# A change to a kernel

A Trainium2 kernel in raw Bass. Each change is traced through the code before it is run; then its result is given, and at the end why.

## The inputs

From the reference program:

~~~python
D_MODEL = 1024
BATCH = 1
SEQ = 512
DEPTH = 1
D_CONV = D_MODEL
CONV_K = 3
HEAD_DIM = 64
N_HEADS = D_MODEL // HEAD_DIM
N_KV_HEADS = 4
GROUP = N_HEADS // N_KV_HEADS
D_ATTN = N_HEADS * HEAD_DIM
D_KV = N_KV_HEADS * HEAD_DIM
WINDOW = 128
BLOCK = 128
ROPE_THETA = 10000.0
D_FF = 2816
N_MOD = 9
EPS = 1e-6
ADA_INIT = 0.5
NEG_INF = -1e30
IN_SPLITS = [D_CONV, D_CONV, D_CONV, D_ATTN, D_KV, D_KV, D_MODEL, D_MODEL]
IN_OFFSETS = [int(o) for o in np.cumsum(IN_SPLITS)[:-1]]
D_IN = int(sum(IN_SPLITS))
MIX_WIDTH = D_MODEL
NSA_WIDTH = MIX_WIDTH // 2
NSA_HEAD_DIM = 64
NSA_HEADS = NSA_WIDTH // NSA_HEAD_DIM
NSA_KV_HEADS = 2
NSA_GROUP = NSA_HEADS // NSA_KV_HEADS
NSA_KV_WIDTH = NSA_KV_HEADS * NSA_HEAD_DIM
CMP_STRIDE = 16
CMP_BLOCK = 2 * CMP_STRIDE
CMP_HIDDEN = 4 * NSA_HEAD_DIM
SEL_BLOCK = 64
N_SELECT = 16
WINDOW_2 = 512
Q_BLOCK = 128
FORCED_SCORE = 1.0e4
MLSTM_WIDTH = MIX_WIDTH - NSA_WIDTH
MLSTM_HEADS = 4
MLSTM_V_DIM = MLSTM_WIDTH // MLSTM_HEADS
def setup_inputs(seed=0):
    out = dict(first_inputs(seed))
    for name, value in second_inputs(seed + 1).items():
        if name != "x":
            out[name + "_2"] = value
    return out
def setup_inputs(seed=0):
    import zlib
    import numpy as np
    out = dict(_drawn_inputs(seed))
    spreads = {}
    factors = {'g_ffn1': 4.738,
     'sinks': 8.0,
     'g_ffn2': 4.909,
     'cmp_pos_k_2': 52.788,
     'cmp_pos_v_2': 7.582,
     'conv_b_2': 6.631,
     'mlstm_norm_2': 3.897,
     'mix_norm_post_2': 3.607,
     'xattn_norm_pre_2': 4.443,
     'mem_norm_2': 2.742,
     'xattn_norm_post_2': 13.285,
     'ffn_norm_pre_2': 11.202,
     'ffn_norm_post_2': 22.535}
    for name, (base, spread) in spreads.items():
        noise = np.random.default_rng([zlib.crc32(name.encode()), seed]).standard_normal(out[name].shape)
        drawn = base * np.exp(spread * noise) if base else spread * noise
        out[name] = __import__('jax').numpy.asarray(drawn.astype(out[name].dtype))
    for name, factor in factors.items():
        out[name] = (out[name] * factor).astype(out[name].dtype)
    return out
~~~

## The kernel

This version passes the check below. Parts that the changes do not touch are left out, as marked.

~~~python
from contextlib import ExitStack
import numpy as np
import concourse.bass as bass
from concourse import mybir
F32 = mybir.dt.float32
F32R = mybir.dt.float32r
ALU = mybir.AluOpType
ACT = mybir.ActivationFunctionType
AX = mybir.AxisListType.X
P = 128
S = 512
D = 1024
DT = D // P
# ... lines 14 to 16 left out
MEM = 256
HD = 64
# ... lines 19 to 21 left out
BLOCK = P * DT * 2 * P
# ... lines 23 to 34 left out
ADA_FIRST = 8
WARM = 3
# ... lines 37 to 57 left out
NDIST = S + P
class Joined:
    def __init__(self, first, second):
        self.first, self.second = first, second
    def __getitem__(self, at):
        rows, t, cut = at
# ... lines 64 to 66 left out
        self.sem, self.names, self.given = sem, names, 0
# ... lines 68 to 74 left out
def build(nc, ten):
    ctx = ExitStack()
    with ctx:
        def sem(name):
            return ctx.enter_context(nc.semaphore(name))
# ... lines 80 to 84 left out
        mods = sb("mods", [P, 72])
        gains = sb("gains", [P, 5, DT])
        negsink = sb("negsink", [P, 16])
        halfnorm = sb("halfnorm", [P, 4])
        c_act = sb("c_act", [P, DT])
        eps, warm = sb("eps", [P, 1]), sb("warm", [P, 1])
# ... lines 91 to 107 left out
        raw = [sb(f"raw{k}", [P, DT, 256]) for k in range(2)]
        w_hi = [sb(f"w_hi{k}", [P, DT, 256], F32R) for k in range(2)]
        with ExitStack() as s:
            ada_slots += [alloc(s, f"ada_slot{b}", [P, 2, D]) for b in (4, 5)]
        w_lo = [sb(f"w_lo{k}", [P, DT, 256], F32R) for k in range(2)]
# ... lines 113 to 121 left out
        square_pair = sb("square", [P, 2, S])
        square = [square_pair[:, k, :] for k in range(2)]
        sumsq = sb("sumsq", [P, S])
# ... lines 125 to 133 left out
        zeros = sb("zeros", [P, 256])
        ones = sb("ones", [P, P])
# ... lines 136 to 138 left out
        ps = ctx.enter_context(nc.psum_tensor("ps", [P, 8, S], F32))
# ... lines 140 to 143 left out
        with ExitStack() as s:
            selector = alloc(s, "selector", [97, NDIST])
            rel = alloc(s, "rel", [97, 8])
            relb = alloc(s, "relb", [97, 8, P])
            biasrow = [alloc(s, f"biasrow{h}", [P, NDIST]) for h in range(8)]
        with ExitStack() as s:
            hid_hi, hid_lo = alloc(s, "hid_hi", [P, 8, S], F32R), alloc(s, "hid_lo", [P, 8, S], F32R)
            y = alloc(s, "y", [P, DT, S])
            with ExitStack() as t:
# ... lines 153 to 155 left out
                ada_acc = [alloc(t, f"ada_acc{k}", [P, D]) for k in range(2)]
# ... lines 157 to 255 left out
        scratch = nc.dram_tensor("bias_rows", (8, P, NDIST), F32, kind="Internal").ap()
# ... lines 257 to 270 left out
        ada_first_in = [sem(f"ada_first_in{b}") for b in range(ADA_FIRST)]
        sel_in, rel_in, mem_in = sem("sel_in"), sem("rel_in"), sem("mem_in")
        raw_in = [sem("raw_in0"), sem("raw_in1")]
        split_hi, split_lo = sem("split_hi"), sem("split_lo")
        block_done, block_used = sem("block_done"), sem("block_used")
        half_done, half_used = sem("half_done"), sem("half_used")
# ... lines 277 to 282 stand in the diff
        sq_ready, sumsq_step = sem("sq_ready"), sem("sumsq_step")
        ms_ready, root_ready = sem("ms_ready"), sem("root_ready")
        rinv_ready, rstd_ready = sem("rinv_ready"), sem("rstd_ready")
        normed_ready, act32_ready, act_ready = sem("normed_ready"), sem("act32_ready"), sem("act_ready")
# ... lines 287 to 295 left out
        relb_ready, brow_sum, brow_copied = sem("relb_ready"), sem("brow_sum"), sem("brow_copied")
# ... lines 297 to 399 left out
        def turned_to(g, rows, width):
# ... lines 401 to 404 left out
            bank = 4 + g % 2 if items[g][0] == "local" else 4
            return ps[0:rows, bank, :].rearrange("p (a n) -> p a n", a=2)[:, :, 0:width]
        HALF = S // 2
# ... lines 408 to 411 left out
        def quad(k, row, column):
            bank = (2 * k, 2 * k + 1, 4 + 2 * k, 5 + 2 * k)[row]
            return ps[:, bank, HALF * column:HALF * column + HALF]
        def quad_row(k, row):
            bank = (2 * k, 2 * k + 1, 4 + 2 * k, 5 + 2 * k)[row]
# ... lines 417 to 443 left out
        def _(sp):
            def load(p, k, stored=None):
                at = 2 * p + k if stored is None else stored
                src = ten["weights"][bass.ds(at * BLOCK, BLOCK)]
                sp.dma_start(raw[k][:].rearrange("p t n -> p (t n)"),
                             src.rearrange("(p n) -> p n", p=P)).then_inc(raw_in[k], 16)
            def next_load(p, k, stored=None):
                sp.wait_ge(split_lo, 2 * p + k - 1)
                load(p, k, stored)
            def load_ada(b, k):
                src = ten["ada"][bass.ds(b * BLOCK, BLOCK)]
                sp.dma_start(ada_raw[k][:].rearrange("p t n -> p (t n)"),
                             src.rearrange("(p n) -> p n", p=P)).then_inc(ada_in[k], 16)
            def next_ada(b, k):
                sp.wait_ge(ada_step, 2 * b - 2)
                load_ada(b, k)
            def load_first(b):
                sp.dma_start(ada_slots[b][:].rearrange("p u n -> p (u n)"),
                             ten["ada"][b * BLOCK:(b + 1) * BLOCK].rearrange("(p n) -> p n", p=P)) \
                    .then_inc(ada_first_in[b], 16)
            for u in range(2):
                sp.dma_start(rel[64 * u:64 * u + 32, :], ten["rel"]).then_inc(rel_in, 16)
            sp.dma_start(selector[64:97, :], ten["selector"]).then_inc(sel_in, 16)
            sp.dma_start(x[:], ten["x"]).then_inc(x_in, 16)
            load_first(0)
            load_first(1)
            sp.dma_start(ident, ten["consts"][:, 0:P]).then_inc(ident_in, 16)
            for b in range(2, ADA_FIRST):
                load_first(b)
            load(0, 0)
            load(0, 1)
            sp.wait_ge(brow_copied, 8)
# ... lines 476 to 481 stand in the diff
            next_ada(ADA_FIRST + 2, 0)
            sp.dma_start(consts[:, P:], ten["consts"][:, P:]).then_inc(consts_in, 16)
            for e, name in enumerate(("w2k", "w2v")):
                sp.dma_start(w2[:, e], ten[name].rearrange("(i p) n -> p i n", p=P)).then_inc(w2_in, 16)
            late = (ADA_BLOCKS - ADA_FIRST) // 2
            with sp.Fori(2, late) as p:
                for k in range(2):
                    next_load(p, k)
                    next_ada(2 * p + k + ADA_FIRST - 1, 1 - k)
# ... lines 491 to 502 left out
            sp.wait_ge(x_kept, 16)
            sp.wait_ge(block_done, done(SEVEN[-1]))
            sp.dma_start(x[:, 0:6, :].rearrange("p t n -> p (t n)"), kept).then_inc(x_back, 16)
            for k in range(2):
                next_load(NB // 2 - 1, k)
            for i, (h, m, n) in enumerate(TAIL_OUT):
                sp.wait_ge(x_ready, 3 * DT + i + 1)
                sp.dma_start(ten["out"][:, m:m + n, token_half(h)],
                             x[:, m:m + n, token_half(h)]).then_inc(y_out, 16)
            sp.wait_ge(y_out, 16 * len(TAIL_OUT))
        @block.tensor
        def _(pe):
            norms, halves = [0], [0]
            def mm(out, lhsT, rhs, start=True, stop=True):
                return nc.tensor.matmul(out, lhsT, rhs, start=start, stop=stop)
            def mm3(out, a_hi, a_lo, b_hi, b_lo, start=True, stop=True):
                mm(out, a_hi, b_hi, start, False)
                mm(out, a_hi, b_lo, False, False)
# ... lines 521 to 531 stand in the diff
                        pe.wait_ge(ready[0], ready[1] + t + 1)
                    for u in range(2):
                        hi, lo = sources[u]
                        cut = slice(u * P, u * P + P)
                        out = ps[:, 2 * k + u, 0:n]
                        mm(out, w_hi[k][:, t, cut], hi[:, t, 0:n], t == 0, False)
                        mm(out, w_hi[k][:, t, cut], lo[:, t, 0:n], False, False)
                        last = mm(out, w_lo[k][:, t, cut], hi[:, t, 0:n], False, t == tiles - 1)
                last.then_inc(block_done, 1)
            def block_by_halves(b, offset):
                k = b % 2
                for t in range(DT):
                    if t == 0:
                        pe.wait_ge(early_lo, 1)
                        pe.wait_ge(block_used, b + 1 - offset)
                    if t == 4:
                        pe.wait_ge(split_lo, b + 1)
# ... lines 549 to 555 left out
            def seven_products(p, k, idx, offset):
# ... lines 557 to 579 left out
                pe.wait_ge(block_used, b + 1 - offset)
# ... lines 581 to 583 left out
                pe.wait_ge(t_low, 4 * idx - 1)
# ... lines 585 to 587 left out
                pe.wait_ge(t_low, 4 * idx)
                product(quad(k, 0, 1), weight(0, up), tokens(0, late)).then_inc(block_done, 1)
            def last_block(b, hi, lo, tiles=DT, offset=0, begin=None):
                k = b % 2
                pe.wait_ge(split_lo, b + 1)
# ... lines 593 to 607 left out
            def block_tm(p, k, hi, lo, tokens=NT, offset=0, between=None):
                b = 2 * p + k
                pe.wait_ge(split_lo, b + 1)
                pe.wait_ge(block_used, b + 1 - offset)
                for i in range(tokens):
                    if between is not None and i == tokens // 2:
                        between()
                    out = ps[:, 2 * k + i // 2, (i % 2) * 256:(i % 2) * 256 + 256]
                    cut = slice(i * P, i * P + P)
                    for t in range(DT):
                        mm(out, hi[:, t, cut], w_hi[k][:, t, :], t == 0, False)
                        mm(out, lo[:, t, cut], w_hi[k][:, t, :], False, False)
                        last = mm(out, hi[:, t, cut], w_lo[k][:, t, :], False, t == DT - 1)
                last.then_inc(block_done, 1)
# ... lines 622 to 630 stand in the diff
                              stop and i == blocks - 1)
                return last
            def begin_stats(blocks=NT):
                mm(ps[:, 4, 0:blocks], zeros[:, 0:P], ones[:, 0:blocks], True, False)
                pe.wait_ge(sumsq_step, 5 * (norms[0] + 1))
                add_columns(sumsq, blocks)
            def begin_stats_alone():
                nn = norms[0]
                mm(ps[:, 4, 0:NT], zeros[:, 0:P], ones[:, 0:NT], True, False)
                for t in range(6):
                    pe.wait_ge(sq_ready, DT * nn + t + 1)
                    last = add_columns(square[t % 2] if t else sumsq)
                    if t:
                        last.then_inc(sumsq_step, 1)
            def end_sums(blocks=NT, dense=False):
                nn = norms[0]
                pe.wait_ge(sq_ready, DT * nn + DT - 1)
                add_columns(square[0], blocks)
                stream(6 * dense)
                pe.wait_ge(sq_ready, DT * nn + DT)
                add_columns(square[1], blocks, stop=True).then_inc(ms_ready, 1)
# ... lines 652 to 665 left out
            def begin_two_stats():
                mm(ps[:, 4, 0:2 * NT], zeros[:, 0:P], ones[:, 0:2 * NT], True, False)
                pe.wait_ge(sumsq_step, 5 * (norms[0] + 1))
# ... lines 669 to 691 left out
            def begin_three_stats(part):
# ... lines 693 to 702 left out
                for i in range(NT):
                    at = e * NT + i
                    mm(ps[:, 4, at:at + 1], sums[:, i * P:i * P + P], ones[:, 0:1], False, False)
            def three_stats():
                nn = norms[0]
                for e in range(2):
                    pe.wait_ge(sq_ready, DT * nn + DT - 1 + e)
# ... lines 710 to 712 left out
                    for i in range(NT):
                        at = 2 * NT + i
# ... lines 715 to 726 left out
            def two_blocks(b0, base, offset):
                for t in range(DT + 1):
                    for k, tile in ((0, t), (1, t - 1)):
                        if not 0 <= tile < DT:
                            continue
                        if tile == 0:
                            pe.wait_ge(split_lo, b0 + k + 1)
                            pe.wait_ge(block_used, b0 + k + 1 - offset)
                        pe.wait_ge(act_ready, base + tile + 1)
                        for u in range(2):
                            cut = slice(u * P, u * P + P)
                            out = ps[:, 2 * k + u, :]
                            mm(out, w_hi[k][:, tile, cut], act_hi[:, tile, :], tile == 0, False)
                            mm(out, w_hi[k][:, tile, cut], act_lo[:, tile, :], False, False)
                            last = mm(out, w_lo[k][:, tile, cut], act_hi[:, tile, :], False, tile == DT - 1)
                        if k == 0 and tile == 3:
# ... lines 743 to 754 stand in the diff
                pe.wait_ge(ada_folded, g - 1)
                for c in range(4):
                    last = mm(ps[32 * c:32 * c + 32, 7, g * DT:g * DT + DT], quarter_sum[:],
                              ada_part[g % 2][:, c:32:4])
                last.then_inc(ada_sum, 1)
            def token_tail(b, tiles):
                def products(k, u, h, first=0, end=tiles):
                    cut = slice(u * P, u * P + P)
                    out, tokens = tail_bank(k, u, h), token_half(h)
                    for t in range(first, end):
# ... lines 765 to 768 left out
                def sums(h, src, stop=False):
                    for i in range(2):
                        at = 2 * h + i
# ... lines 772 to 777 left out
                def half_rstd(h):
                    pe.wait_ge(rinv_ready, norms[0] + 1)
                    for i in range(2):
                        at = 2 * h + i
# ... lines 782 to 785 left out
                for k in range(2):
                    pe.wait_ge(split_lo, b + k + 1)
# ... lines 788 to 803 left out
                products(1, 1, 1, tiles - 1).then_inc(tail_done, 1)
# ... lines 805 to 809 left out
            def ffn(idx, b0, act_base, offset=0, begin=None, paired=False, tail=False):
                src = [(act_hi, act_lo)] * 2
                hid = [(hid_hi, hid_lo)] * 2
                ada = idx == 0
                groups = iter([None, *range(2, 9)] if ada else [])
                for third, n in enumerate(THIRDS):
                    s = (b0 + 12 * third) // 2
                    for first, end in gu_loops(n, ada):
                        if paired and third == 0:
                            two_blocks(b0, act_base, offset)
                            block_by_halves(b0 + 2, offset)
                            block_fm(s + 1, 1, src, offset=offset)
                            first = 2
# ... lines 823 to 828 stand in the diff
                                    block_fm(s + i, k, src, (act_ready, act_base), offset=offset)
                        if plain < end:
                            with pe.Fori(plain, end) as i:
                                for k in range(2):
                                    seven_products(s + i, k, idx, offset)
                        g = next(groups, None)
                        if g is not None:
                            ada_folded_columns(g)
                    s += n // 2
                    ready = hid_ready, hid_base(idx, third)
# ... lines 839 to 852 left out
            def attention(g0, g1, fill=None, behind=None, ahead=None):
                def part(r):
# ... lines 855 to 857 left out
                    if c == 0 and u == 0:
                        pe.wait_ge(split_lo, b + 1)
                        if m:
                            pe.wait_ge(block_used, used(b - 1))
                    if c == 0 and u == 1:
                        pe.wait_ge(half_used, halves[0])
# ... lines 864 to 933 left out
                def product(g):
# ... lines 935 to 952 left out
                    tiles = key_tiles(g)
# ... lines 954 to 1021 left out
                for g in range(g0, g1):
# ... lines 1023 to 1027 left out
                    if behind is not None and g >= g1 - 2:
                        behind(g - g1 + 2, 0, 4)
                product(g1 - 1)
            for k in range(START):
                pe.wait_ge(filled, 1)
# ... lines 1033 to 1063 stand in the diff
            with pe.Fori(0, 6) as i:
                for k in range(2):
                    block_fm(AT["conv"] // 2 + i, k, act, (act_ready, 8))
            mix = [(act_hi, act_lo), (hid_hi, hid_lo)]
            with pe.Fori(0, 4) as i:
                for k in range(2):
                    block_fm(AT["zconv"] // 2 + i, k, mix, (hid_ready, FT))
# ... lines 1071 to 1097 left out
            pe.wait_ge(split_lo, AT["misc"] + 1)
# ... lines 1099 to 1315 left out
        def _(act):
            norms = [0]
            count = {"normed": 0, "half": 0}
            def fn(out, in_, func=ACT.Copy, **kw):
                return nc.scalar.activation(out, in_, func, **kw)
# ... lines 1321 to 1334 left out
            def squares(t, src, n=S):
                nn = norms[0]
                if t == 0:
                    if nn:
                        act.wait_ge(ms_ready, nn)
                    fn(sumsq[:, 0:n], src, ACT.Square).then_inc(sq_ready, 1)
                    norms[0] += 1
                    return
                nn -= 1
                if t == DT - 2:
                    fn(warm[:], eps[:, 0:1], ACT.Sqrt)
                if t >= 3 or nn:
                    act.wait_ge(sumsq_step, 5 * nn + max(0, t - 2))
                fn(square[t % 2][:, 0:n], src, ACT.Square).then_inc(sq_ready, 1)
# ... lines 1349 to 1352 left out
            def prenorm(shift=None, first=0, end=DT, after=None, full=None):
                for t in range(first, end):
                    if after is not None and t:
                        after(t - 1)
                    act.wait_ge(normed_ready, count["normed"] + 1)
                    count["normed"] += 1
                    if shift is None:
                        source = gained[t % 4] if full is None else full[:, t, :]
                        fn(act_hi[:, t, :], source).then_inc(act32_ready, 1)
                    else:
                        fn(act_hi[:, t, :], gained[t % 4], ACT.Identity,
                           bias=shift[:, t:t + 1]).then_inc(act32_ready, 1)
# ... lines 1365 to 1544 left out
            def attention(g0, g1, fill=None, ahead=None):
# ... lines 1546 to 1556 left out
                def copy(g):
# ... lines 1558 to 1565 left out
                    rows, width = min(nkeys(g), P), P * len(key_tiles(g))
# ... lines 1567 to 1599 left out
                if items[g0][0] == "sparse":
# ... lines 1601 to 1604 left out
                    for a in range(g0, g1, 3):
# ... lines 1606 to 1634 left out
                        if items[a] == ("sparse", 2, 3, 0):
                            act.wait_ge(block_used, used(AT["mo"] + 1))
                            fn(mo[:], mo[:], ACT.Tanh, scale=0.5).then_inc(ca.sem, ca.one("mo"))
# ... lines 1638 to 1642 left out
                    if g > g0:
                        outs(g - 1)
                outs(g1 - 1)
            act.dma_start(cols[:], ten["cols"]).then_inc(cols_in, 16)
            act.dma_start(selector[0:33, :], ten["selector"]).then_inc(sel_in, 16)
            act.wait_ge(cols_in, 16)
            fn(c_act[:], col("c", 0, DT), ACT.Silu).then_inc(c_ready, 1)
# ... lines 1650 to 1673 stand in the diff
                if t == 0:
                    act.wait_ge(raw_in[1], 16)
                if t < 4:
# ... lines 1677 to 1683 stand in the diff
            prenorm(mods[:, 24:32])
            for i in range(4):
                for u in range(2):
# ... lines 1687 to 1701 left out
            for r in range(5):
# ... lines 1703 to 1709 left out
                fn(unrot[b % 2][:], ps[:, 2 * (b % 2):2 * (b % 2) + 2, :],
                   scale=-HD ** -0.5 if r < 4 else 1.0).then_inc(unrot_ready, 1)
# ... lines 1712 to 1783 left out
            rows = scratch.rearrange("h p n -> h (p n)")[:, P - 1:P - 1 + P * (NDIST - 1)]
# ... lines 1785 to 1883 left out
            for q in range(4):
                hi_next(AT["xq"] + q)
                pair = slice(2 * q, 2 * q + 2)
                fn(mn_hi[:, pair, :], kx[:, pair, :]).then_inc(qk_hi, 1)
                act.wait_ge(block_done, done(AT["xq"] + q))
                fn(qx_hi[:, pair, :], ps[:, 2 * (q % 2):2 * (q % 2) + 2, :],
                   scale=-MEM ** -0.5).then_inc(qk_hi, 1)
# ... lines 1891 to 1895 left out
            fn(root[:, NT:], twosum[:, NT:], ACT.Sqrt, bias=eps[:, 0:1], scale=1.0 / D).then_inc(froot_ready, 1)
            prenorm(full=act_full3)
            act.wait_ge(x_ready, 3 * DT)
            act.dma_start(kept, x[:, 0:6, :].rearrange("p t n -> p (t n)")).then_inc(x_kept, 16)
# ... lines 1900 to 1910 stand in the diff
                if t == 3:
                    pool.wait_ge(split_lo, 1)
                ins = nc.gpsimd.tensor_tensor(w_lo[1][:, pair, :], raw[1][:, pair, :],
                                              w_hi[1][:, pair, :].bitcast(F32), ALU.subtract)
                if t == 3:
                    ins.then_inc(split_lo, 1)
# ... lines 1917 to 1924 left out
            def sum_square(t):
                pool.wait_ge(sq_ready, DT * XPRE_NORM + t + 1)
                if t > 1:
                    pool.wait_ge(sumsq_step, 5 * XPRE_NORM + t - 1)
                nc.gpsimd.tensor_tensor(sumsq[:], sumsq[:], square[t % 2][:], ALU.add).then_inc(sumsq_step, 1)
# ... lines 1930 to 1943 left out
            pool.wait_ge(split_lo, b)
            for t in range(4):
                pair = slice(2 * t, 2 * t + 2)
                ins = nc.gpsimd.tensor_tensor(w_lo[1][:, pair, :], raw[1][:, pair, :],
                                              w_hi[1][:, pair, :].bitcast(F32), ALU.subtract)
            ins.then_inc(split_lo, 1)
        @block.vector
        def _(dve):
# ... lines 1952 to 1975 left out
            def add_squares(t, n=S):
                nn = norms[0]
                if t in (0, DT - 2, DT - 1):
                    return
                dve.wait_ge(sq_ready, DT * nn + t + 1)
                if t > 1:
                    dve.wait_ge(sumsq_step, 5 * nn + t - 1)
                v.tensor_tensor(sumsq[:, 0:n], sumsq[:, 0:n], square[t % 2][:, 0:n],
                                ALU.add).then_inc(sumsq_step, 1)
# ... lines 1985 to 1998 left out
            def prenorm_pair(gain, first):
# ... lines 2000 to 2003 left out
                for t in range(first, first + 2):
                    count["act32"] += 1
                    dve.wait_ge(act32_ready, count["act32"])
                    v.tensor_tensor(act_lo[:, t, :], gained[t % 4], act_hi[:, t, :].bitcast(F32),
                                    ALU.subtract).then_inc(act_ready, 1)
            def prenorm(gain, shift=None, begin=None):
                def low(t):
                    dve.wait_ge(act32_ready, count["act32"] - DT + t + 1)
                    high = act_hi[:, t, :].bitcast(F32)
                    if shift is None:
                        ins = v.tensor_tensor(act_lo[:, t, :], gained[t % 4], high, ALU.subtract)
                    else:
                        ins = v.scalar_tensor_tensor(out=act_lo[:, t, :], in0=gained[t % 4],
                                                     scalar=shift[:, t:t + 1], in1=high,
                                                     op0=ALU.add, op1=ALU.subtract)
# ... lines 2019 to 2029 stand in the diff
                low(DT - 2)
                low(DT - 1)
            def scaled(t, name):
# ... lines 2033 to 2039 left out
            def update_last(b, gate, third):
                k = b % 2
                for u in range(2):
# ... lines 2043 to 2049 left out
                    if gate is not None:
                        ins = v.scalar_tensor_tensor(out=x[:, m, :], in0=sums, scalar=gate[:, m:m + 1],
                                                     in1=x[:, m, :], op0=ALU.mult, op1=ALU.add)
                    elif third == 0:
                        ins = v.tensor_copy(y[:, m, :], sums)
                    else:
                        ins = v.tensor_tensor(y[:, m, :], y[:, m, :], sums, ALU.add)
                    ins.then_inc(block_used if u else half_used, 1)
            def update(p, k, m, gate, third):
# ... lines 2059 to 2066 left out
                for u in range(2):
                    at = slice(m + u, m + u + 1) if isinstance(m, int) else bass.ds(m + u, 1)
# ... lines 2069 to 2087 left out
            def ada_fold(g):
                dve.wait_ge(ada_step, DT * (g + 1))
                turned_sums = act32[:].rearrange("p a n -> p (a n)")
                v.transpose(turned_sums, ada_acc[g % 2][:]).then_inc(ada_turned, 1)
                dve.wait_ge(ada_turned, g - 1)
                if g >= 4:
                    dve.wait_ge(ada_sum, g - 1)
                v.tensor_reduce(ada_part[g % 2][:], turned_sums.rearrange("p (b i) -> p b i", i=32),
                                AX, ALU.add).then_inc(ada_folded, 1)
            def ada_start(g):
                if g < 4:
                    dve.wait_ge(ada_sum, g - 1)
                else:
                    dve.wait_ge(ada_folded, g - 3)
                v.memset(ada_acc[g % 2][:], 0.0).then_inc(ada_zero, 1)
                dve.wait_ge(ada_zero, g - 1)
            def ada_block(g, i, k):
                slot = ada_raw[k]
                dve.wait_ge(ada_in[k], 16 * (2 * g + i - 3))
                for u in range(2):
                    t = 4 * i + 2 * k + u
                    at = slice(t, t + 1) if isinstance(t, int) else bass.ds(t, 1)
                    dve.wait_ge(ada_step, DT * g + t)
# ... lines 2111 to 2137 stand in the diff
                link(v.tensor_tensor(mods[:, cut], ps[:, 7, cut], col("b_ada", 8 * first, 8 * (end - first)),
                                     ALU.add))
            def gain(i, scale, name):
                return v.scalar_tensor_tensor(out=gains[:, i, :], in0=mods[:, 8 * scale:8 * scale + 8],
                                              scalar=1.0, in1=col(name, 0, DT), op0=ALU.add,
                                              op1=ALU.mult)
            def token_tail(b0, tiles):
                def add_y(i, m, h, sums, n=2):
                    dve.wait_ge(tail_done, i)
                    at = y[:, m:m + n, token_half(h)]
                    v.tensor_tensor(at, at, sums.rearrange("p (a n) -> p a n", a=n),
                                    ALU.add).then_inc(tail_used, 1)
                def sum_half(h):
                    at = sumsq[:, token_half(h)]
                    dve.wait_ge(tail_square, 3 if h else 1)
                    for u in range(2):
                        ins = v.tensor_tensor(at, at, tail_squares(2 * h)[:, u * HALF:u * HALF + HALF], ALU.add)
                        if u == 0:
                            link(ins)
                    ins.then_inc(tail_summed, 1)
# ... lines 2158 to 2170 left out
                def add_half(h, m, at, n=2):
# ... lines 2172 to 2174 left out
                    dve.wait_ge(v_step, at)
# ... lines 2176 to 2213 left out
            def ffn(b0, gate, ada=False, gained=False, second_split=False, tail=False):
                offset = 4 if gate is None else 0
                groups = iter(range(2, 9) if ada else [])
                for third, n in enumerate(THIRDS):
# ... lines 2218 to 2220 left out
                    for first, end in gu_loops(n, ada):
# ... lines 2222 to 2224 left out
                        def step(i, k):
# ... lines 2226 to 2234 left out
                            at = slice(2 * i + k, 2 * i + k + 1) if isinstance(i, int) else bass.ds(2 * i + k, 1)
# ... lines 2236 to 2274 left out
            def ffn_seven(idx, b0, gate):
# ... lines 2276 to 2279 left out
                def low_half(b, half):
                    k = b % 2
                    tiles = slice(4 * half, 4 * half + 4)
# ... lines 2283 to 2286 left out
                def low(b):
                    p, k = divmod(b, 2)
                    dve.wait_ge(split_hi, b + 1)
                    ins = v.tensor_tensor(w_lo[k][:], raw[k][:], w_hi[k][:].bitcast(F32), ALU.subtract)
                    if b not in SEVEN:
                        ins.then_inc(split_lo, 1)
# ... lines 2293 to 2403 left out
            def attention(g0, g1, fill=None, take_half=None, ahead=None):
# ... lines 2405 to 2426 left out
                def norm(g):
# ... lines 2428 to 2434 left out
                    for a in range(2):
                        gate = None
                        if ph == "sparse":
                            at = 1 + 3 * j + br + 12 * a
# ... lines 2439 to 2527 left out
            for h in range(8):
                rows = slice(64 * (h % 2), 64 * (h % 2) + 33)
                last = v.tensor_scalar(relb[rows, h, :], ones[rows, :], rel[rows, h:h + 1], None,
                                       ALU.mult)
            last.then_inc(relb_ready, 1)
# ... lines 2533 to 2552 stand in the diff
            v.tensor_tensor(quarter_sum[:], ada_part[0][:], ada_part[1][:],
                            ALU.add).then_inc(quarter_ready, 1)
            dve.wait_ge(quarter_ready, 1)
            dve.wait_ge(brow_out, 16 * 8)
            ffn(AT["ffn1"], gains[:, 3], ada=True, second_split=True)
# ... lines 2558 to 2560 left out
            v.tensor_scalar(gains[:, 4, :], mods[:, 64:72], 0.5, None, ALU.mult) \
# ... lines 2562 to 2608 left out
            def rotated_low(r):
                dve.wait_ge(qk_hi, r + 1)
                if r < 4:
                    pair = slice(2 * r, 2 * r + 2)
# ... lines 2613 to 2679 left out
            def take(b, out, scale=None):
                lo_next(b)
                dve.wait_ge(block_done, done(b))
                if scale is None:
                    ins = v.tensor_copy(out, banks(b))
                else:
                    ins = v.tensor_scalar(out, banks(b), scale, None, ALU.mult)
# ... lines 2687 to 3038 left out
    rows, n = w.shape
# ... lines 3040 to 3050 left out
        first = 0
# ... lines 3052 to 3064 left out
    rows = heads_to_rows(local_head, 16)
# ... lines 3066 to 3084 left out
    rows = heads_to_rows(sparse_head, 8)
# ... lines 3086 to 3129 left out
        src = m + HD // 2 if d < HD // 2 else m - HD // 2
# ... lines 3131 to 3147 left out
    half = buckets // 2
# ... lines 3149 to 3155 left out
def kernel(**inputs):
# ... lines 3157 to 3172 left out
    ten = {name: nc.dram_tensor(f"in_{name}", value.shape, F32, kind="ExternalInput").ap()
           for name, value in arrays.items()}
    ten["out"] = nc.dram_tensor("result", (P, DT, S), F32, kind="ExternalOutput").ap()
# ... lines 3176 to 3179 left out
~~~

## The check

Each version is built for the chip and then run in the instruction-level simulator with its race detector on. The run must end, and the outputs must be finite and agree with the reference within bounds. A version can fail by a data race, a semaphore race, a deadlock, NaN or inf, wrong values, a read of memory that it has not written, or a refusal by the build. The simulator fills memory that was never written with NaN and refuses most reads of bytes that still belong to an earlier tile. The race detector takes semaphore waits and drains, with what follows from them, as order. Queue order serves between TensorE's matmuls and transposes, except in the row-tile case below; on another engine it does not order a compute instruction's write after an earlier compute instruction's read, whatever the distance. It also counts as data races, when nothing orders them, two engines on one PSUM bank and 32-partition quadrant, reads included; two matmuls from different row tiles of one tiling mode into one bank and quadrant; and two Pool instructions in which different Q7 cores both read or both write the same 16 partitions, the cores being counted from each operand's start partition. A wait on an engine's compute instruction covers its earlier compute instructions. Most reads of SBUF or PSUM bytes last written under another tensor's name are refused, padding included.

## Change 1, to the kernel above

~~~diff
--- before.py
+++ after.py
@@ -277,6 +277,7 @@
         ada_in = [sem("ada_in0"), sem("ada_in1")]
         ada_step, ada_sum = sem("ada_step"), sem("ada_sum")
         ada_zero = sem("ada_zero")
+        ada_used, first_lo = sem("ada_used"), sem("first_lo")
         quarter_ready, ada_turned, ada_folded = sem("quarter_ready"), sem("ada_turned"), sem("ada_folded")
         filled, v_step = sem("filled"), sem("v_step")
         c_ready, mods_ready = sem("c_ready"), sem("mods_ready")
@@ -476,6 +477,7 @@
             for h in range(8):
                 sp.dma_start(scratch[h], biasrow[h][:]).then_inc(brow_out, 16)
             next_load(1, 0)
+            sp.wait_ge(ada_used, ADA_FIRST)
             next_ada(ADA_FIRST, 0)
             next_ada(ADA_FIRST + 1, 1)
             next_load(1, 1)
@@ -521,11 +523,17 @@
                 return mm(out, a_lo, b_hi, False, stop)
             def wait(steps, name):
                 pe.wait_ge(steps.sem, steps.at(name))
-            def block_fm(p, k, sources, ready=None, tiles=DT, n=S, offset=0, between=None):
+            def block_fm(p, k, sources, ready=None, tiles=DT, n=S, offset=0, between=None,
+                         halves=False):
                 b = 2 * p + k
-                pe.wait_ge(split_lo, b + 1)
+                if halves:
+                    pe.wait_ge(first_lo, 1)
+                else:
+                    pe.wait_ge(split_lo, b + 1)
                 pe.wait_ge(block_used, b + 1 - offset)
                 for t in range(tiles):
+                    if halves and t == 4:
+                        pe.wait_ge(split_lo, b + 1)
                     if between is not None and t == 2:
                         between()
                     if ready is not None:
@@ -622,9 +630,9 @@
             def keep_warm(n):
                 for _ in range(n):
                     mm(ps[:, 6, 0:P], ones[:], zeros[:, 0:P])
-            def stream(n):
+            def stream(n, bank=6):
                 for _ in range(n):
-                    mm(ps[:, 6, 0:256], ones[:].bitcast(F32R), zeros[:].bitcast(F32R))
+                    mm(ps[:, bank, 0:256], ones[:].bitcast(F32R), zeros[:].bitcast(F32R))
             def add_columns(src, blocks=NT, stop=False):
                 for i in range(blocks):
                     last = mm(ps[:, 4, i:i + 1], src[:, i * P:i * P + P], ones[:, 0:1], False,
@@ -743,12 +751,39 @@
                             last.then_inc(early_used, 1)
                         if tile == DT - 1:
                             last.then_inc(block_done, 1)
-            def ada_columns(g):
-                pe.wait_ge(ada_step, DT * (g + 1))
-                for j in range(DT):
-                    last = mm(ps[:, 7, g * DT + j:g * DT + j + 1], ada_acc[g % 2][:, j * P:j * P + P],
-                              ones[:, 0:1])
-                last.then_inc(ada_sum, 1)
+            def ada_products(b, warm=0):
+                g, i = divmod(b, 4)
+                out = ps[:, 7, g * DT:g * DT + DT]
+                if b == 0:
+                    pe.wait_ge(c_ready, 1)
+                    mm(ps[:, 7, 0:2 * DT], zeros[:, 0:P], ones[:, 0:2 * DT], True, False)
+                if i == 3:
+                    pe.wait_ge(ada_step, DT * (g + 1))
+                    for j in range(DT):
+                        mm(out[:, j:j + 1], ada_acc[g][:, j * P:j * P + P], ones[:, 0:1], False, False)
+                stream(warm, 3)
+                pe.wait_ge(ada_first_in[b], 16)
+                for u in range(2) if i == 3 else (1,):
+                    t = 2 * i + u
+                    for j in range(DT):
+                        last = mm(out[:, j:j + 1], ada_slots[b][:, u, j * P:j * P + P], c_act[:, t:t + 1],
+                                  False, (g, t, j) == (1, DT - 1, DT - 1))
+                    if u == 0:
+                        stream(3, 3)
+                last.then_inc(ada_sum if i == 3 else ada_used, 1)
+            def bias_row_sums(pair):
+                if pair >= 2:
+                    pe.wait_ge(brow_copied, 2 * pair - 2)
+                k = 4 * (pair % 2)
+                pieces = (((k, 0, 0, S), (k + 1, 0, S, NDIST)),
+                          ((k + 1, P, 0, S - P), (k + 2, 0, S - P, NDIST)))
+                for piece in range(2):
+                    for u in range(2):
+                        rows = slice(64 * u, 64 * u + 33)
+                        bank, at, first, end = pieces[u][piece]
+                        last = mm(ps[:, bank, at:at + end - first],
+                                  relb[rows, 2 * pair + u, :], selector[rows, first:end])
+                last.then_inc(brow_sum, 1)
             def ada_folded_columns(g):
                 if g == 2:
                     pe.wait_ge(quarter_ready, 1)
@@ -823,6 +858,10 @@
                         plain = end
                         if idx >= 1:
                             plain = 2 if third == 0 else 0
+                        if idx == 0 and third == 0:
+                            block_fm(s, 0, src, (act_ready, act_base), offset=offset, halves=True)
+                            block_fm(s, 1, src, offset=offset)
+                            first = 1
                         if plain > first:
                             with pe.Fori(first, plain) as i:
                                 for k in range(2):
@@ -1033,31 +1072,30 @@
                 mm(ps[:, 6, k:k + 1], ones[:], ones[:, 0:1]).then_inc(block_done, 1)
             pe.wait_ge(sel_in, 32)
             pe.wait_ge(relb_ready, 1)
-            for pair in range(4):
-                if pair >= 2:
-                    pe.wait_ge(brow_copied, 2 * pair - 2)
-                k = 4 * (pair % 2)
-                for first, end in ((0, S), (S, NDIST)):
-                    for u in range(2):
-                        rows = slice(64 * u, 64 * u + 33)
-                        last = mm(ps[:, k + 2 * u + first // S, 0:end - first],
-                                  relb[rows, 2 * pair + u, :], selector[rows, first:end])
-                last.then_inc(brow_sum, 1)
+            for pair in range(3):
+                bias_row_sums(pair)
+            ada_products(0)
+            bias_row_sums(3)
+            ada_products(1)
             pe.wait_ge(brow_copied, 8)
             begin_stats()
+            stream(6, 3)
             pe.wait_ge(sq_ready, DT)
             add_columns(square[0])
             add_columns(square[1], stop=True).then_inc(ms_ready, 1)
-            ada_columns(0)
+            ada_products(2, 6)
+            ada_products(3, 6)
             pe.wait_ge(ident_in, 16)
             pe.wait_ge(rinv_ready, 1)
             for i in range(NT):
                 last = mm(ps[:, 5, i * P:i * P + P], rinv[:, i:i + 1].to_broadcast([P, P]), ident)
             last.then_inc(rstd_ready, 1)
             norms[0] += 1
-            keep_warm(4 * WARM)
-            ada_columns(1)
-            keep_warm(5 * WARM)
+            ada_products(4, 6)
+            ada_products(5, 8)
+            ada_products(6, 8)
+            ada_products(7, 12)
+            stream(20)
             ffn(0, AT["ffn1"], 0)
             act = [(act_hi, act_lo)] * 2
             stats(begun=True)
@@ -1650,24 +1688,26 @@
             def bias_rows(pair):
                 act.wait_ge(brow_sum, pair + 1)
                 for u in range(2):
-                    k = 4 * (pair % 2) + 2 * u
-                    fn(biasrow[2 * pair + u][:], ps[:, k:k + 2, :].rearrange("p a n -> p (a n)")[:, 0:NDIST],
+                    k = 4 * (pair % 2)
+                    rows = ps[:, k:k + 3, :].rearrange("p a n -> p (a n)")
+                    fn(biasrow[2 * pair + u][:], rows[:, u * NDIST:u * NDIST + NDIST],
                        scale=-1.0).then_inc(brow_copied, 1)
+            bias_rows(0)
             act.wait_ge(x_in, 16)
             for t in range(3):
                 squares(t, x[:, t, :])
-            bias_rows(0)
+            bias_rows(1)
             squares(3, x[:, 3, :])
-            bias_rows(1)
+            bias_rows(2)
             squares(4, x[:, 4, :])
-            bias_rows(2)
             squares(5, x[:, 5, :])
             bias_rows(3)
             squares(6, x[:, 6, :])
             squares(7, x[:, 7, :])
             take_root()
-            act.wait_ge(raw_in[0], 16)
-            for u in range(2):
+            def first_hi_half(u):
+                if u == 0:
+                    act.wait_ge(raw_in[0], 16)
                 half = slice(4 * u, 4 * u + 4)
                 fn(w_hi[0][:, half, :], raw[0][:, half, :]).then_inc(split_hi if u else first_hi, 1)
             def second_hi(t):
@@ -1677,7 +1717,7 @@
                     pair = slice(2 * t, 2 * t + 2)
                     fn(w_hi[1][:, pair, :], raw[1][:, pair, :]).then_inc(split_hi if t == 3 else second_quarter, 1)
             act.wait_ge(mods_ready, 1)
-            prenorm(mods[:, 0:8], after=second_hi)
+            prenorm(mods[:, 0:8], after=lambda t: first_hi_half(t) if t < 2 else second_hi(t - 2))
             ffn(AT["ffn1"], x, second_split=True)
             take_root()
             act.wait_ge(mods_ready, 2)
@@ -1900,11 +1940,6 @@
             ffn_seven(2, AT["ffn3"], y)
         @block.gpsimd
         def _(pool):
-            for t in range(1, DT - 2):
-                pool.wait_ge(sq_ready, t + 1)
-                if t > 1:
-                    pool.wait_ge(sumsq_step, t - 1)
-                nc.gpsimd.tensor_tensor(sumsq[:], sumsq[:], square[t % 2][:], ALU.add).then_inc(sumsq_step, 1)
             for t in range(4):
                 pool.wait_ge(split_hi if t == 3 else second_quarter, 2 if t == 3 else t + 1)
                 pair = slice(2 * t, 2 * t + 2)
@@ -2019,11 +2054,10 @@
                     ins.then_inc(act_ready, 1)
                 count["act32"] += DT
                 for t in range(DT):
-                    if begin is not None and t == 1:
-                        begin()
-                        low(0)
-                    if t >= 2 and (begin is None or t > 2):
+                    if t >= 2:
                         low(t - 2)
+                        if begin is not None and t < 4:
+                            begin(t - 2)
                     v.scalar_tensor_tensor(out=gained[t % 4], in0=x[:, t, :], scalar=gain[:, t:t + 1],
                                            in1=ps[:, 5, :], op0=ALU.mult,
                                            op1=ALU.mult).then_inc(normed_ready, 1)
@@ -2111,27 +2145,23 @@
                     v.scalar_tensor_tensor(out=ada_acc[g % 2][:], in0=slot[:, u, :],
                                            scalar=c_act[:, at], in1=ada_acc[g % 2][:],
                                            op0=ALU.mult, op1=ALU.add).then_inc(ada_step, 1)
-            def ada_first_block(b):
+            def ada_first_tile(b):
+                g, i = divmod(b, 4)
                 dve.wait_ge(ada_first_in[b], 16)
-                acc = ada_acc[b // 4]
-                for u in range(2):
-                    t = 2 * (b % 4) + u
-                    if t == 0:
-                        ins = v.tensor_scalar(acc[:], ada_slots[b][:, u, :], c_act[:, t:t + 1], None,
-                                              ALU.mult)
-                    else:
-                        dve.wait_ge(ada_step, 2 * b + u)
-                        ins = v.scalar_tensor_tensor(out=acc[:], in0=ada_slots[b][:, u, :],
-                                                     scalar=c_act[:, t:t + 1], in1=acc[:],
-                                                     op0=ALU.mult, op1=ALU.add)
-                    ins.then_inc(ada_step, 1)
+                at = c_act[:, 2 * i:2 * i + 1]
+                if i == 0:
+                    ins = v.tensor_scalar(ada_acc[g][:], ada_slots[b][:, 0, :], at, None, ALU.mult)
+                else:
+                    dve.wait_ge(ada_step, DT * g + 3 * i)
+                    ins = v.scalar_tensor_tensor(out=ada_acc[g][:], in0=ada_slots[b][:, 0, :], scalar=at,
+                                                 in1=ada_acc[g][:], op0=ALU.mult, op1=ALU.add)
+                ins.then_inc(ada_step, 2 if i == 2 else 3)
             def first_low(u):
                 dve.wait_ge(split_hi if u else first_hi, 1)
                 half = slice(4 * u, 4 * u + 4)
-                ins = v.tensor_tensor(w_lo[0][:, half, :], raw[0][:, half, :],
-                                      w_hi[0][:, half, :].bitcast(F32), ALU.subtract)
-                if u == 1:
-                    ins.then_inc(split_lo, 1)
+                v.tensor_tensor(w_lo[0][:, half, :], raw[0][:, half, :],
+                                w_hi[0][:, half, :].bitcast(F32),
+                                ALU.subtract).then_inc(split_lo if u else first_lo, 1)
             def modulation(first, end):
                 dve.wait_ge(ada_sum, end)
                 cut = slice(8 * first, 8 * end)
@@ -2533,20 +2563,25 @@
             for k in range(START):
                 v.memset(nmx[k][:], 0.0).then_inc(block_used, 1)
             dve.wait_ge(c_ready, 1)
-            for b in range(6):
-                ada_first_block(b)
+            add_squares(1)
+            add_squares(2)
+            ada_first_tile(0)
+            add_squares(3)
+            add_squares(4)
+            add_squares(5)
+            for b in (1, 2):
+                ada_first_tile(b)
             norms[0] += 1
             dve.wait_ge(root_ready, 1)
             v.reciprocal(rinv[:, 0:NT], root[:, 0:NT]).then_inc(rinv_ready, 1)
-            ada_first_block(6)
-            ada_first_block(7)
-            first_low(0)
+            for b in (4, 5, 6):
+                ada_first_tile(b)
             modulation(0, 2)
             gain(0, 1, "g_ffn1").then_inc(mods_ready, 1)
             v.tensor_scalar(negsink[:], col("sinks", 0, 16), -1.0, None, ALU.mult)
             dve.wait_ge(mods_ready, 1)
             dve.wait_ge(rstd_ready, 1)
-            prenorm(gains[:, 0], mods[:, 0:8], begin=lambda: first_low(1))
+            prenorm(gains[:, 0], mods[:, 0:8], begin=first_low)
             dve.wait_ge(ident_in, 16)
             link(v.tensor_tensor(ada_part[0][:], ident[:, 0:32], ident[:, 32:64], ALU.add))
             link(v.tensor_tensor(ada_part[1][:], ident[:, 64:96], ident[:, 96:P], ALU.add))
~~~

### Trace

1. Hunks in order.
- New semaphores `ada_used`, `first_lo`.
- SP waits `ada_used >= ADA_FIRST` before `next_ada(ADA_FIRST, 0)`.
- `block_fm` gains `halves`, waiting `first_lo` then `split_lo`.
- `stream` gains a bank argument.
- `ada_columns` becomes `ada_products` (bank 7, `ada_slots`, `c_act`); `bias_row_sums` packs a pair of rows into three banks.
- `ffn` peels its first two blocks.
- The PE opening is reordered, with every `stream` but the last in bank 3.
- ACT `bias_rows` reads three banks and moves; `first_hi_half` runs inside `prenorm`.
- Pool loses its first sums of squares; DVE takes them with `add_squares`.
- DVE `prenorm` calls `begin(0)` and `begin(1)`.
- `ada_first_tile` replaces `ada_first_block`; `first_low` signals `first_lo`.

2. Geometry of `bias_row_sums`. NDIST = 512 + 128 = 640. For pair 0, k = 0: u = 0 writes bank 0 columns 0-511 (selector 0-511) and bank 1 columns 0-127 (512-639). u = 1 writes bank 1 columns 128-511 (0-383) and bank 2 columns 0-255 (384-639). Flat offsets are 0-639 and 640-1279, as `rows[:, u * NDIST:u * NDIST + NDIST]` reads. Each piece stays in one bank. Pairs 1 and 3 use banks 4-6, pairs 0 and 2 banks 0-2. Values agree.

3. Could a `start` in the shared bank spoil the neighbour's columns? Each output has a single matmul with the default `start=True`, which clears bits and not data, so finished columns survive. That closes.

4. Are the writers of the shared bank ordered? The loop issues, for pair 0: M1 rows 0:33 into bank 0; M2 rows 64:97 into bank 1 columns 128-511; M3 rows 0:33 into bank 1 columns 0-127; M4 rows 64:97 into bank 2. A contraction of 33 partitions starting at 0 or at 64 occupies two different row tiles of the same shape. M2 and M3 are adjacent, from different row tiles, and both write bank 1 on all 128 partitions, hence all four quadrants. Disjoint columns do not help: the Trainium skill's PSUM page says that different row tiles may not access one bank at the same time and that software has to synchronise them. No wait stands between M2 and M3; the only increment is on M4. The removed code used `k + 2 * u + first // S`, which kept u = 0 in banks k, k+1 and u = 1 in k+2, k+3. Queue order does not serve across row tiles of one tiling mode in one bank and quadrant, so this is a PSUM race, repeated for every pair.

5. PE against ACT on those banks. `bias_rows(pair)` waits `brow_sum >= pair + 1`, set after M4. Pair 2 waits `brow_copied >= 2`, pair 3 `>= 4`, so reused banks have been read. The bank 3 streams touch no bank of `bias_rows`. `begin_stats` in bank 4 follows `brow_copied >= 8`. Closed.

6. Bank 7 accumulation. `ada_products(0)` issues a zero matmul with start over columns 0-15; all later products have `start=False`. For g = 0 tiles 0, 2, 4 come through `ada_acc[0]`, tiles 1, 3, 5 through u = 1, and block 3 adds tiles 6 and 7: all eight. g = 1 likewise into columns 8-15. `c_act` is guarded by `c_ready`, slots by `ada_first_in[b]`. All in one PE queue with full-height contraction. Correct.

7. `ada_step`: increments 3, 3, 2 for i = 0, 1, 2 give 3, 6, 8, then 11, 14, 16. Waits are 3 and 6 for g = 0, 11 and 14 for g = 1, and PE waits 8 and 16. All are met, and DVE issues 0, 1, 2, 4, 5, 6 in order. SP's own `next_ada(8, 0)` wait of 14 is reachable.

8. `ada_used`: it is created by this diff, so all of its uses are printed. The increment is `last.then_inc(ada_sum if i == 3 else ada_used, 1)`, once per call. Blocks 0, 1, 2, 4, 5, 6 raise `ada_used` to 6; blocks 3 and 7 raise `ada_sum` to 2, which `modulation(0, 2)` needs. SP asks `sp.wait_ge(ada_used, ADA_FIRST)` with ADA_FIRST = 8. Can anything supply the other two? No other line names it. SP stops there for ever; `next_ada` for blocks 8 and 9 and `next_load(1, 1)` are never issued. Behind step 4, then, stands a certain hang.

9. Which comes first? The pair 0 matmuls need only `filled`, `sel_in`, `relb_ready` and the preceding opening. SP reaches its `ada_used` wait after `brow_copied >= 8`, which needs all four pairs, so M2 and M3 have run by then. The hang shows only when the other engines have run dry. The race is therefore met earlier.

10. DVE squares. `add_squares(1)` waits `sq_ready >= 2`, after ACT's Square into `sumsq`; t = 2 to 5 wait `sumsq_step >= t - 1`. `norms[0]` is still 0 and is raised after the five adds. ACT's t = 3 waits `sumsq_step >= 1` before rewriting `square[1]`. The count of five meets `begin_stats`. The block removed from Pool took the same waits with it. Closed.

11. First weight halves. ACT at t = 1 runs `first_hi_half(0)` after `raw_in[0] >= 16`, at t = 2 `first_hi_half(1)`, at t = 3 to 6 `second_hi(0..3)`; t = 7 passes 4, for which the printed guard `if t < 4` does no split. DVE at t = 2 runs `low(0)` then `first_low(0)`, at t = 3 `low(1)` then `first_low(1)`. ACT does not need DVE's later tile for those halves, so no cycle arises. PE takes `first_lo >= 1` for tiles 0-3 and `split_lo >= 1` at tile 4. Pool's `split_lo >= 1` wait keeps its second increment behind DVE's first. Closed.

12. Weighing. Two faults stand: M2 and M3 of different row tiles in one bank with nothing between them, on every schedule and at the very start, and the `ada_used` total of 6 against a wait for 8, certain but felt later. The forecast is that the race detector reports the PSUM bank conflict first; if it let that pair through, the run would hang on SP.

Verdict before the run: it fails with a data race (chance of passing: 2 in 100).

### Result

The version failed with a data race.

~~~text
PsumBankConflict: PSUM bank conflict (core 0): PE WRITE(ps) and the earlier PE WRITE(ps) both use PSUM bank 1, partitions 0-31, and nothing orders them: the earlier instruction is PE instruction #4 and engine PE is only synchronized with PE instructions through #0. PSUM collision: two Tensor Engine matmuls from different row tiles (stationary operands at SBUF partitions 64 and 0, tiling mode 64x128) write the same PSUM bank quadrant (partitions 0-127 and 0-127) without ordering. The PE array runs different row tiles of one tiling mode concurrently; on trn2 this is NRT error 1004 (PSUM_COLLISION) at 4 or more fp32 columns per matmul and silently wrong sums at 1-2 columns.
Prior Instruction I-262 :  PE Matmult out=[dt.float32@ps_set+640:[[4096, 128], [1, 384]]] in=[dt.float32@selector_set+40960:[[640, 33], [1, 384]], dt.float32@relb_set+65664:[[1024, 33], [1, 128]]] start_tensor_calc=True stop_tensor_calc=True tile_size=(64, 128) tile_position=(64, 0) 
Current Instruction I-263 :  PE Matmult out=[dt.float32@ps_set+512:[[4096, 128], [1, 128]]] in=[dt.float32@selector_set+512:[[640, 33], [1, 128]], dt.float32@relb_set:[[1024, 33], [1, 128]]] start_tensor_calc=True stop_tensor_calc=True tile_size=(64, 128) tile_position=(0, 0) 
  F
~~~

## Trying a fix

Step 4 found it: I-262 is M2 (row tile 64, columns 128-511), I-263 M3 (row tile 0, columns 0-127), both bank 1. The tail after `F` is cut. M3 needs a wait on M2. Step 8's total and, likely, repeated peeling in `gu_loops` also need mending.

~~~diff
--- before.py
+++ after.py
@@ -478,5 +478,5 @@
                 sp.dma_start(scratch[h], biasrow[h][:]).then_inc(brow_out, 16)
             next_load(1, 0)
-            sp.wait_ge(ada_used, ADA_FIRST)
+            sp.wait_ge(ada_sum, 2)
             next_ada(ADA_FIRST, 0)
             next_ada(ADA_FIRST + 1, 1)
@@ -779,4 +779,6 @@
                           ((k + 1, P, 0, S - P), (k + 2, 0, S - P, NDIST)))
                 for piece in range(2):
+                    if piece:
+                        pe.wait_ge(brow_sum, 2 * pair + 1)
                     for u in range(2):
                         rows = slice(64 * u, 64 * u + 33)
@@ -784,5 +786,5 @@
                         last = mm(ps[:, bank, at:at + end - first],
                                   relb[rows, 2 * pair + u, :], selector[rows, first:end])
-                last.then_inc(brow_sum, 1)
+                    last.then_inc(brow_sum, 1)
             def ada_folded_columns(g):
                 if g == 2:
@@ -859,5 +861,5 @@
                         if idx >= 1:
                             plain = 2 if third == 0 else 0
-                        if idx == 0 and third == 0:
+                        if idx == 0 and third == 0 and first == 0:
                             block_fm(s, 0, src, (act_ready, act_base), offset=offset, halves=True)
                             block_fm(s, 1, src, offset=offset)
@@ -1687,5 +1689,5 @@
             fn(c_act[:], col("c", 0, DT), ACT.Silu).then_inc(c_ready, 1)
             def bias_rows(pair):
-                act.wait_ge(brow_sum, pair + 1)
+                act.wait_ge(brow_sum, 2 * pair + 2)
                 for u in range(2):
                     k = 4 * (pair % 2)
~~~

Each pair now raises `brow_sum` twice: PE waits for M2 before M3, and ACT waits for both pieces, so the three-bank layout stays. `ada_sum >= 2` marks block 7, which follows every earlier product and `ada_step >= 16`, so SP can go on. The `first == 0` guard is neutral if the loop is single. The main risks are a left-out use of `brow_sum` and faults further on that the early stop hid. Chance of passing: 77 in 100.

The patched version passed the check.

The run confirms the patch as a whole; it was not run on a chip. M2 now completes before M3 starts, which cures the race and keeps the three-bank layout. The two piece groups of a pair can no longer overlap. No run tested the `ada_sum` wait or the `first == 0` guard alone; the guard guesses at `gu_loops`, which is left out. `ada_used` now has no waiter and could be removed.

## Why change 1 failed

Matmuls from different row tiles of one tiling mode may not write one PSUM bank and quadrant without a wait or an explicit drain between them, even on disjoint columns. The rule stands in the check and in the Trainium skill's PSUM page, which measures error 1004 on a chip at 4 or more fp32 columns per matmul. Before the change, `k + 2 * u + first // S` gave each row tile banks of its own.

The trace in hindsight. The forecast was right, and step 4 decided it.

Step 8's second fault holds on recount, but the hang was not run, because the race came first, as step 9 argued. The patched version lacks it: `sp.wait_ge(ada_sum, 2)` is met by blocks 3 and 7.

Step 1 listed the peel in `ffn`, and step 11 followed its waits, but no step asked whether it could run again in a later range. The patched version adds `first == 0` to its test. A repeated peel would be a third fault, but `gu_loops` is left out, and no run shows that it occurred.

To carry over. When matmul outputs are repacked to share a PSUM bank and quadrant, compare the operands' start partitions of the matmuls that meet there: different row tiles of one tiling mode need a wait or an explicit drain between them even on disjoint columns. When one line raises one of two semaphores, recount the increments left for each wait.
